# A change to a kernel

A Trainium2 kernel in raw Bass. Each change is traced through the code before it is run; then its result is given, and at the end why.

## The inputs

From the reference program:

~~~python
D_MODEL = 1024
BATCH = 1
SEQ = 1024
DEPTH = 1
D_MIX = D_MODEL
HY_WIDTH = D_MIX // 4
LRU_WIDTH = D_MIX // 4
MLA_HEADS = 8
MLA_V_DIM = (D_MIX - HY_WIDTH - LRU_WIDTH) // MLA_HEADS
MLA_NOPE_DIM = MLA_V_DIM
MLA_ROPE_DIM = MLA_V_DIM // 2
MLA_KV_LORA = 4 * MLA_V_DIM
MLA_Q_LORA = 12 * MLA_V_DIM
ROPE_THETA = 10000.0
Q_BLOCK = 128
HY_ORDER = 2
HY_SHORT_CONV = 3
HY_POS_EMB = 33
HY_FILTER_FFN = 64
HY_FAST_DECAY = 0.3
HY_SLOW_DECAY = 1.5
HY_DECAY_TARGET = 1e-2
LRU_BLOCKS = 4
LRU_BLOCK_WIDTH = LRU_WIDTH // LRU_BLOCKS
LRU_CONV = 4
LRU_C = 8.0
N_EXPERTS = 16
EC_CAPACITY_FACTOR = 2
EXPERT_FF = D_MODEL
EPS = 1e-5
IN_SIZES = [(HY_ORDER + 1) * HY_WIDTH, LRU_WIDTH, LRU_WIDTH, MLA_Q_LORA, MLA_KV_LORA, MLA_ROPE_DIM]
N_IN = sum(IN_SIZES)
IN_SPLITS = [int(v) for v in np.cumsum(IN_SIZES)[:-1]]
kernel_name = "hybrid_hyena_rglru_mla_ecmoe_encoder"
F32 = jnp.float32
~~~

The reference program's inputs, by name, type and shape:

~~~text
x: float32 [1, 1024, 1024]
ln_in_g: float32 [1024]
ln_in_b: float32 [1024]
w_in: float32 [1, 1024, 2336]
hy_conv_w: float32 [1, 3, 768]
hy_conv_b: float32 [1, 768]
hy_ffn_w1: float32 [1, 33, 64]
hy_ffn_b1: float32 [1, 64]
hy_sin_f1: float32 [1, 64]
hy_ffn_w2: float32 [1, 64, 64]
hy_ffn_b2: float32 [1, 64]
hy_sin_f2: float32 [1, 64]
hy_ffn_w3: float32 [1, 64, 1024]
hy_skip: float32 [1, 2, 256]
lru_conv_w: float32 [1, 4, 256]
lru_conv_b: float32 [1, 256]
lru_wa: float32 [1, 2, 4, 64, 64]
lru_ba: float32 [1, 2, 256]
lru_wx: float32 [1, 2, 4, 64, 64]
lru_bx: float32 [1, 2, 256]
lru_lambda: float32 [1, 2, 256]
mla_q_norm_g: float32 [1, 768]
mla_w_uq: float32 [1, 768, 768]
mla_kv_norm_g: float32 [1, 256]
mla_w_ukv: float32 [1, 256, 1024]
group_norm_g: float32 [1, 1024]
w_out: float32 [1, 1024, 1024]
ln_mix_g: float32 [1, 1024]
ln_mix_b: float32 [1, 1024]
router_w: float32 [1, 1024, 16]
exp_w_gate: float32 [1, 16, 1024, 1024]
exp_w_up: float32 [1, 16, 1024, 1024]
exp_w_down: float32 [1, 16, 1024, 1024]
ln_ffn_g: float32 [1, 1024]
ln_ffn_b: float32 [1, 1024]
~~~

## The kernel

This version passes the check below. Parts that the changes do not touch are left out, as marked.

~~~python
import numpy as np
import concourse.bass as bass
from concourse import mybir
from contextlib import ExitStack
F32 = mybir.dt.float32
F32R = mybir.dt.float32r
U32 = mybir.dt.uint32
ALU = mybir.AluOpType
ACT = mybir.ActivationFunctionType
AX = mybir.AxisListType
P = 128
D = 1024
T = 1024
KT = D // P
TT = T // P
HALF = 512
HYW = D // 4
LRW = D // 4
NH, DV, DR = 8, 64, 32
# ... lines 20 to 36 left out
def shape_constants():
# ... lines 38 to 48 left out
    lo, hi = np.log(1e-2) / 1.5, np.log(1e-2) / 0.3
    deltas = np.abs(np.linspace(lo, hi, HYW, dtype=f32))
# ... lines 51 to 69 left out
def encoder(nc, A, out):
    ctx = ExitStack()
    with ctx:
        def sem(name):
            return ctx.enter_context(nc.semaphore(name))
# ... lines 75 to 77 left out
        def mem(at, *dims, p0=0, p1=P):
            n = int(np.prod(dims))
            assert at + n <= WORDS
            return shaped(arena[p0:p1, at:at + n], dims)
# ... lines 82 to 89 left out
        def parts(at, *dims, p1=P):
            n = int(np.prod(dims))
            both = nc.alloc_sbuf_tensor_at(f"split_at_{at}_{dims[-1]}", [P, 2 * n], F32R, offset=ARENA_AT + 4 * at)
            return shaped(both[0:p1, 0:n], dims), shaped(both[0:p1, n:2 * n], dims), shaped(both[0:p1, 0:n].bitcast(F32), dims)
        def bank(b, n=1, p0=0, p1=P):
            return psum[p0:p1, HALF * b:HALF * (b + n)]
        def dram(name, shape):
            return nc.dram_tensor(name, shape, F32, kind="Internal").ap()
        xhat_dram = dram("xhat_scratch", [T, D])
        x1_dram = dram("x1_scratch", [T, D])
        acc_dram = dram("acc_scratch", [T, D])
        ident, ones = mem(0, 128), mem(128, 128)
# ... lines 102 to 126 left out
        xT = mem(9168, KT, T)
# ... lines 128 to 132 left out
        xr_in = mem(46032, 3, D)
# ... lines 134 to 136 left out
        win_w = mem(33744, 3, KT, 256)
# ... lines 138 to 151 left out
        hs = mem(17360, 2, T)
# ... lines 153 to 155 left out
        wq = mem(26576, 6, NH * DV)
        wqr = mem(29648, 6, NH * DR)
        wk, wv = mem(31184, 2, NH * DV), mem(32208, 2, NH * DV)
        cq, ckv = mem(39888, 6, T), mem(46032, 2, T)
        kr = mem(48080, T)
        sq = mem(49104, T)
        yT_hy = mem(50128, 2, T)
        v_at, o_at = mem(9168, TT, NH * DV), mem(27600, TT, NH * DV)
        rot = mem(784, 128)
        qrope, rtmp, rtmp_k = mem(25552, T), mem(52176, T), mem(25552, T)
        q_at = [mem(13264, NH // 2, T, p1=DQ), mem(976, NH // 2, T, p1=DQ)]
        k_at = [mem(19408, NH // 2, T, p1=DV), mem(33744, NH // 2, T, p1=DV)]
        qs = [parts(23504, T, p1=DQ), parts(39888, T, p1=DQ)]
        ks = [parts(37840, T, p1=DQ), parts(41936, T, p1=DQ)]
# ... lines 170 to 181 stand in the diff
        affT = mem(9168, T // 2, p1=NE2)
        WC, WS = 12, 4
        wraw = mem(28624, WC, 4 * HALF)
        wsplit = [parts(12240 + 4096 * i, 4, HALF) for i in range(WS)]
        xe, xeT, hidT = mem(976, 2, D), parts(3024, KT, CAP), parts(7120, KT, CAP)
        sil, hid, ye = mem(5072, 2, HALF), mem(6096, D), mem(9168, 2, D)
        best, idxs = mem(10192, 4, CAP, p1=NE2), mem(10704, CAP, p1=NE2).bitcast(U32)
        pick = mem(10832, 3, NE)
        gff, bff = mem(28624, D), mem(29648, D)
        fin = mem(16336, TT, D)
        fin_rstd = mem(696, TT)
        s_tab, s_par, s_wint, s_fmat = sem("tables_ld"), sem("params_ld"), sem("window_ld"), sem("filter_mats_ld")
        s_x = [sem(f"x_ld{i}") for i in range(3)]
        s_eps, s_parT, s_parc = sem("eps_set"), sem("params_turned"), sem("params_copied")
        s_fmm, s_arg, s_sin, s_f3 = sem("ffn_psum"), sem("sine_arg"), sem("sine_done"), sem("filter_psum")
        s_hw, s_hab = sem("filter_windowed"), sem("filter_folded")
        s_st, s_sd, s_xn, s_xst, s_xp, s_xT = sem("in_stats"), sem("in_root"), sem("in_normed"), sem("xhat_stored"), sem("x_turned"), sem("xT_done")
        s_dft, s_fodd, s_kf = sem("filter_sums_psum"), sem("filter_odd_copied"), sem("spectra_done")
        s_w = [sem(f"w_in_ld{i}") for i in range(3)]
        s_pj, s_pja, s_pjv = sem("proj_psum"), sem("proj_read_act"), sem("proj_read_dve")
        s_ut, s_uta, s_utv = sem("hyena_turned"), sem("hyena_copied_act"), sem("hyena_copied_dve")
        s_dmat = sem("dft_ld")
        s_fold, s_uf, s_yf, s_yfu = sem("folded"), sem("spectrum_psum"), sem("product_done"), sem("product_used")
        s_inv, s_od, s_z = sem("inverse_psum"), sem("odd_copied"), sem("z_done")
        s_hsd, s_hyn, s_hyT, s_hyc = sem("hyena_root"), sem("hyena_normed"), sem("hyena_back_psum"), sem("hyena_out")
        s_zero, s_lw, s_spa, s_spv = sem("zeroed"), sem("lru_w_ld"), sem("softplus_exp"), sem("softplus_done")
# ... lines 208 to 214 stand in the diff
        s_pta, s_ptv, s_pv, s_ov = sem("probsT_act"), sem("probsT_dve"), sem("pv_psum"), sem("o_done")
        s_osd, s_on, s_oT = sem("o_root"), sem("o_normed"), sem("o_turned")
        s_yh, s_yl = sem("mixer_high"), sem("mixer_split")
        s_wo, s_woh, s_wol = [sem(f"w_out_ld{i}") for i in range(2)], sem("w_out_high"), sem("w_out_split")
        s_gb, s_rw, s_gff = sem("gains_ld"), sem("router_w_ld"), sem("ffn_gains_ld")
        s_xh = [sem(f"xhat_ld{i}") for i in range(2)]
        s_res, s_mix, s_mixu, s_mst, s_msd, s_x1 = sem("residual"), sem("mix_psum"), sem("mix_read"), sem("mix_stats"), sem("mix_root"), sem("x1_done")
        s_x1st, s_acst, s_acc = [sem(f"x1_stored{i}") for i in range(2)], [sem(f"acc_stored{i}") for i in range(2)], sem("acc_scaled")
        s_x1p, s_x1ta, s_x1tv, s_lg = sem("x1_turned"), sem("x1T_act"), sem("x1T_dve"), sem("logits")
        s_rm, s_re, s_aff, s_afT = sem("router_max"), sem("router_exp"), sem("affinity"), sem("affinity_turned")
        s_topk, s_idxp, s_idxc = sem("topk_done"), sem("idx_turned"), sem("idx_ready")
        s_wc, s_wcu = [sem(f"expert_w_ld{c}") for c in range(WC)], sem("expert_w_used")
        s_ie, s_xe = sem("expert_idx"), [sem(f"xe_gathered{i}") for i in range(2)]
# ... lines 228 to 246 left out
        def flat(ap3):
            return ap3.rearrange("p a b -> p (a b)")
# ... lines 249 to 256 left out
        N_HY, I_LR, I_LG, I_KV, I_KR, I_CQ = 6, 6, 8, 10, 12, 13
        CHUNKS = [(256 * c, 256) for c in range(5)] + [(KV0, 256), (KR0, DR)] + [(CQ0 + 256 * c, 256) for c in range(3)]
        LAST = [1, 3, 5, 7, 9, 11, 12, 14, 16, 18]
        def chunk_of(i):
            return min(c for c in range(len(CHUNKS)) if LAST[c] >= i)
        def proj_bank(i):
            return 2 * (i % 2) if i < N_HY else 6 if i < I_LG else 4 + 2 * (i % 2)
        def proj_before(i):
            return max([j for j in range(i) if proj_bank(j) == proj_bank(i)], default=None)
        def dve_reads(i):
            return sum(j not in (I_LG, I_LG + 1, I_KR) for j in range(i + 1))
        def act_read(i):
            if i in (I_KV, I_KV + 1):
                return s_sq, i - I_KV + 1
# ... lines 271 to 277 stand in the diff
            return sum(kind != "rope" for kind, _ in HEADS[:u + 1])
        block = ctx.enter_context(nc.Block())
        @block.sync
        def _(sp):
            sp.dma_start(mem(0, 256), A["c_tab"]).then_inc(s_tab, 16)
            for i in range(3):
                sp.dma_start(xr_in[:, i, :], x_tok[:, i, :]).then_inc(s_x[i], 16)
            for at, src in ((C_HYW, A["hy_conv_w"][0].rearrange("k (m p) -> (k m) p", p=P)),
                            (C_HYB, A["hy_conv_b"][0].rearrange("(m p) -> m p", p=P)),
                            (C_LRW, A["lru_conv_w"][0].rearrange("k (m p) -> (k m) p", p=P)),
                            (C_LRB, A["lru_conv_b"][0].rearrange("(m p) -> m p", p=P)),
                            (C_BA, A["lru_ba"][0].rearrange("k (m p) -> (k m) p", p=P)),
                            (C_BX, A["lru_bx"][0].rearrange("k (m p) -> (k m) p", p=P)),
# ... lines 291 to 330 left out
            for dst, name, n_k, d0 in ((wq, "mla_w_uq", 6, 0), (wqr, "mla_w_uq", 6, DV), (wk, "mla_w_ukv", 2, 0), (wv, "mla_w_ukv", 2, DV)):
                w = dst.shape[2] // NH
                for k in range(n_k):
                    src = A[name][0, P * k:P * k + P, :].rearrange("p (h n) -> p h n", h=NH)[:, :, d0:d0 + w]
                    sp.dma_start(dst[:, k, :].rearrange("p (h n) -> p h n", h=NH), src).then_inc(s_mw, 16)
# ... lines 336 to 348 left out
            sp.wait_ge(s_qkl, 4)
            for k in range(KT):
                if k >= 2:
                    sp.wait_ge(s_wol, k - 1)
                sp.dma_start(wout_in[:, k % 2, :], A["w_out"][0, P * k:P * k + P, :]).then_inc(s_wo[k % 2], 16)
            sp.wait_ge(s_pv, NH * TT)
            for dst, src in ((gin, A["ln_in_g"]), (bin_, A["ln_in_b"]), (gmix, A["ln_mix_g"][0]), (bmix, A["ln_mix_b"][0])):
                sp.dma_start(dst, src.partition_broadcast(P)).then_inc(s_gb, 16)
            for i in range(2):
                sp.dma_start(xres[:, i, :], xh_tok[:, i, :]).then_inc(s_xh[i], 16)
# ... lines 359 to 361 left out
                if c < 8:
                    half, kind, k = c // 4, ("exp_w_gate", "exp_w_up")[c % 4 // 2], c % 2
                else:
                    half, kind, k = c % 2, "exp_w_down", (c - 8) // 2
                w = A[kind][0]
                w = w[e] if isinstance(e, int) else w[bass.ds(e, 1)].rearrange("a k n -> (a k) n")
                src = w[HALF * k:HALF * k + HALF, HALF * half:HALF * half + HALF]
                sp.dma_start(wraw[:, c].rearrange("p (k n) -> p k n", k=4), rows(src)).then_inc(s_wc[c], 16)
            load_chunk(0, 0)
            for i in range(TT):
                sp.wait_ge(s_x1, i + 1)
                sp.dma_start(x1_tok[:, i, :], x1t[:, i % 2, :]).then_inc(s_x1st[i % 2], 16)
                if i + 2 < TT:
# ... lines 375 to 386 stand in the diff
                    sp.wait_ge(s_wlo, WC * e + (c + 1 - WC))
                    load_chunk(e, c)
            sp.wait_ge(s_wlo, WC * (NE - 1) + 1)
            for dst, name in ((gff, "ln_ffn_g"), (bff, "ln_ffn_b")):
                sp.dma_start(dst, A[name][0].partition_broadcast(P)).then_inc(s_gff, 16)
            sp.wait_ge(s_sc, 16 * NE)
            for i in range(TT):
                sp.dma_start(fin[:, i, :], acc_tok[:, i, :]).then_inc(s_fx[i], 16)
            for i in range(TT):
                sp.wait_ge(s_fo, i + 1)
                sp.dma_start(out_tok[:, i, :], fin[:, i, :]).then_inc(s_out, 16)
            sp.wait_ge(s_out, 16 * TT)
        @block.gpsimd
        def _(pool):
            link = links(pool, s_pool)
            pool.memset(eps, EPS).then_inc(s_eps, 1)
            for nt in range(8):
# ... lines 404 to 408 left out
                pool.tensor_tensor(hf[:, nt, 1, :], fwd, bwd, ALU.subtract).then_inc(s_hab, 1)
# ... lines 410 to 413 left out
            for i in range(TT):
                res = xres[:, i % 2, :]
# ... lines 416 to 438 left out
            for c in range(WS):
                _, lo, hi = wsplit[c]
                pool.wait_ge(s_whi, c + 1)
                pool.tensor_tensor(flat(lo), wraw[:, c], flat(hi), ALU.subtract).then_inc(s_wlo, 1)
# ... lines 443 to 450 left out
            with pool.Fori(0, (NE - 4) // 4) as group:
                for i in range(2, 6):
                    finish(4 * group + i, i % 4, True)
# ... lines 454 to 460 left out
        def _(act):
# ... lines 462 to 471 left out
            def x_copy(i):
                act.wait_ge(s_xp, i + 1)
                src = bank(4 + 2 * (i % 2), 2)
                for k in range(KT):
# ... lines 476 to 494 left out
            for jt in range(4):
# ... lines 496 to 498 left out
                a(fodd[:, 0, :], bank(4 * (jt % 2) + 1), ACT.Copy).then_inc(s_fodd, 1)
                a(fodd[:, 1, :], bank(4 * (jt % 2) + 3), ACT.Copy).then_inc(s_fodd, 1)
            def hy_copy(m):
                act.wait_ge(s_ut, 2 * m + 1)
                a(g_hy[:, m // 2, :, 0, P * (m % 2):P * (m % 2) + P],
                  bank(4).rearrange("p (i c) -> p i c", i=4), ACT.Copy).then_inc(s_uta, 1)
# ... lines 505 to 514 left out
            def odd_copies(o):
                for i in range(4):
# ... lines 517 to 519 left out
                    a(odd, bank(i)[:, HYW:], ACT.Copy).then_inc(s_od, 1)
# ... lines 521 to 537 left out
            for c in range(2):
                act.wait_ge(s_hyT, c + 1)
                a(yT_hy[:, c, HALF:T], bank(2 * c), ACT.Copy)
                a(yT_hy[:, c, HALF - 1::-1], bank(2 * c + 1), ACT.Copy).then_inc(s_hyc, 1)
# ... lines 542 to 565 left out
            squares(I_KV, 0)
            gates(0)
            squares(I_KV + 1, 1)
            gates(1)
            rms_root(rb, 2, KVL)
            act.wait_ge(s_pj, I_KR + 1)
            act.wait_ge(s_zero, 2)
            a(kr[DV:DQ, :], bank(proj_bank(I_KR), 2, DV, DQ), ACT.Copy).then_inc(s_pja, 1)
            gates(2)
            squares(I_CQ, 2)
            squares(I_CQ + 1, 3)
            gates(3)
            for c in range(2, 6):
# ... lines 579 to 587 stand in the diff
                a(sq, hs[:, c, :], ACT.Square).then_inc(s_sq, 1)
            rms_root(rb_lru, 10, LRW)
            def heads_copy(u):
                act.wait_ge(s_hp, u + 1)
                kind, i = HEADS[u]
                if kind == "rope":
                    if i:
                        act.wait_ge(s_qro, 1)
                    dst, src = qrope, bank(heads_bank(u), 2)
                else:
                    at = (k_at if kind == "key" else q_at)[i // 2]
                    dst, src = at[0:DV, 2 * i % 4, :], bank(heads_bank(u), 2, 0, DV)
                a(dst, src, ACT.Copy).then_inc(s_hpa, 1)
            def head_high(h, part):
                if h >= 2:
                    act.wait_ge(s_qk, TT * (h - 1))
                if part == 0:
                    a(qs[h % 2][0][0:DQ, :], q_at[h // 4][:, h % 4, :], ACT.Copy).then_inc(s_qkh, 1)
                else:
                    a(ks[h % 2][0][0:DV, :], k_at[h // 4][:, h % 4, :], ACT.Copy).then_inc(s_qkh, 1)
            def rotary_high(slot):
                a(ks[slot][0][DV:DQ, :], kr[DV:DQ, :], ACT.Copy).then_inc(s_qkh, 1)
            def probs_copy(n):
                act.wait_ge(s_tr, 2 * n + 1)
                if n >= 2:
                    act.wait_ge(s_pv, n - 1)
                a(pT[:, n % 2, 0:HALF], bank(4), ACT.Copy).then_inc(s_pta, 1)
            for u in range(len(HEADS)):
# ... lines 616 to 623 left out
            act.wait_ge(s_hp, len(HEADS))
            act.wait_ge(s_hpa, len(HEADS))
            act.wait_ge(s_hpv, dve_heads(len(HEADS) - 1))
            act.wait_ge(s_qro, 2)
            for n in range(NH * TT):
                h, qt = divmod(n, TT)
                act.wait_ge(s_nm, n + 1)
                if n >= 2:
                    act.wait_ge(s_tr, 2 * (n - 1))
                a(p_at[:, n % 2, :], bank(2 * (n % 2), 2), ACT.Exp, scale=SCALE, bias=nm[:, n % 2:n % 2 + 1],
                  accum_out=rsum[:, n % 4:n % 4 + 1]).then_inc(s_exp, 1)
                if n >= 1:
                    probs_copy(n - 1)
                if n == 0:
                    rotary_high(1)
                if h + 1 < NH and qt in (1, 3):
                    head_high(h + 1, qt // 2)
                if n in WOUT_AT:
# ... lines 642 to 657 stand in the diff
                if t < TT:
                    act.wait_ge(s_ov, NH * TT - TT + t + 1)
                    link(a(o_sq, o_at[:, t, :], ACT.Square, accum_out=ass[:, t:t + 1]))
                    a(asd[:, t:t + 1], ass[:, t:t + 1], ACT.Sqrt, scale=1.0 / (NH * DV), bias=eps).then_inc(s_osd, 1)
                if t:
                    y_copy(t - 1)
            def router_exp(i):
                act.wait_ge(s_rm, i + 1)
                a(aff[:, i % 4, 32 * (i // 4):32 * (i // 4) + NE], bank(6)[:, NE * (i % 2):NE * (i % 2) + NE], ACT.Exp, bias=rmx[:, i % 2:i % 2 + 1],
                  accum_out=rsm[:, i % 2:i % 2 + 1]).then_inc(s_re, 1)
            for i in range(TT + 2):
                if i < TT:
                    act.wait_ge(s_mst, i + 1)
                    a(sd[:, i % 2:i % 2 + 1], mv[:, i % 2, 1:2], ACT.Sqrt, bias=eps).then_inc(s_msd, 1)
                    act.wait_ge(s_x1, i + 1)
# ... lines 673 to 679 stand in the diff
                if 1 <= i <= TT:
                    act.wait_ge(s_x1p, 2 * i - 1)
                    if i >= 3:
                        act.wait_ge(s_lg, i - 2)
                    a(x1T[(i - 1) % 2][:, 0:HALF], bank(4), ACT.Copy).then_inc(s_x1ta, 1)
                if i >= 2:
                    router_exp(i - 2)
            def high(e, c):
                act.wait_ge(s_wc[c], 16 * e + 16)
                if not (isinstance(e, int) and WC * e + c < WS):
                    act.wait_ge(s_wcu, WC * e + (c + 1 - WS))
                a(flat(wsplit[c % WS][0]), wraw[:, c], ACT.Copy).then_inc(s_whi, 1)
            def turned(dst, b, bank_, event, n, done):
                act.wait_ge(event, n)
                a(flat(dst[0])[:, HALF * b:HALF * b + HALF], bank(bank_), ACT.Copy).then_inc(done, 1)
            def expert(e, slot, first, last):
                for c in range(WC):
                    ahead = c + WS - 1
                    if (ahead < WC or not last) and not (first and slot == 0 and ahead < WS):
                        high(e + ahead // WC, ahead % WC)
                    if c in (1, 5):
                        act.wait_ge(s_wcu, WC * e + (c + 1))
# ... lines 702 to 706 left out
                    if c == 10:
                        act.wait_ge(s_wcu, WC * e + 11)
                        if not first:
                            act.wait_ge(s_sc, 16 * e - 16)
                        a(ye[:, slot, 0:HALF], bank(6), ACT.Copy, scale=gate_e[:, slot:slot + 1]).then_inc(s_yea, 1)
# ... lines 712 to 728 left out
            for i in range(TT):
# ... lines 730 to 733 left out
                a(fin[:, i, :], fin[:, i, :], ACT.Copy, scale=fin_rstd[:, i:i + 1]).then_inc(s_fn, 1)
        @block.tensor
        def _(pe):
            mm = pe.matmul
            def x_turn(i):
# ... lines 739 to 741 left out
                for k in range(KT):
                    ins = pe.transpose(bank(4 + 2 * (i % 2), 2)[:, P * k:P * k + P], xr_in[:, i % 3, P * k:P * k + P], ident)
# ... lines 744 to 748 left out
            pe.transpose(bank(0)[:, 0:N_PAR], prow, ident[0:N_PAR, 0:N_PAR]).then_inc(s_parT, 1)
            pe.transpose(bank(1, p1=FFN)[:, 0:4], frow, ident[0:4, 0:4]).then_inc(s_parT, 1)
# ... lines 751 to 780 left out
            def project(i):
                c = chunk_of(i)
                c0, w = PROJ[i]
                at = c0 - CHUNKS[c][0]
                p0 = DV if i == I_KR else 0
                pe.wait_ge(s_w[c % 3], 16 * (c // 3 + 1))
                before = proj_before(i)
                if before is not None:
                    pe.wait_ge(*act_read(before))
                    pe.wait_ge(s_pjv, dve_reads(before))
                for k in range(KT):
                    for j in range(2):
                        ins = mm(bank(proj_bank(i) + j, 1, p0, p0 + w), win_w[:, c % 3, k, at:at + w], xT[:, k, HALF * j:HALF * j + HALF],
                                 start=(k == 0), stop=(k == KT - 1))
                ins.then_inc(s_pj, 1)
            def hy_turn(m):
                pe.wait_ge(s_pjv, m + 1)
                for half in range(2):
                    if m:
                        pe.wait_ge((s_uta, s_utv)[half], m)
                    for i in range(4):
                        t0 = HALF * half + P * i
                        ins = pe.transpose(bank(4 + half)[:, P * i:P * i + P], u_hy[:, m, t0:t0 + P], ident)
                    ins.then_inc(s_ut, 1)
            pe.wait_ge(s_kf, 16)
            for m in range(N_HY):
                project(m)
# ... lines 808 to 839 left out
            project(I_LR)
            conv(1)
            pe.wait_ge(s_yf, 16)
            for i in range(I_LR + 1, I_KV):
                project(i)
            pe.wait_ge(s_hyn, 1)
            for c in range(2):
                for half in range(2):
                    for i in range(4):
                        ins = pe.transpose(bank(2 * c + half)[:, P * i:P * i + P], zbuf[:, i, half, P * c:P * c + P], ident)
                ins.then_inc(s_hyT, 1)
            def gates(q):
                d, c = divmod(q, 2)
# ... lines 853 to 860 left out
                        ins = mm(bank(g), lruw[:, 4 * d + 2 * g + c, :], xr[:, c, HALF * j:HALF * j + HALF], start=True, stop=True)
                    ins.then_inc(s_gmm, 1)
            def sum_squares(n, first, last):
                if n == 2 or n == 8:
                    pe.wait_ge(s_rsd, 1 if n == 2 else 2)
                pe.wait_ge(s_sq, n + 1)
                for j in range(2):
                    ins = mm(bank(2 + j), ones, sq[:, HALF * j:HALF * j + HALF], start=first, stop=last)
                ins.then_inc(s_ssq, 1)
            project(I_KV)
            gates(0)
            project(I_KV + 1)
            sum_squares(0, True, False)
# ... lines 874 to 879 stand in the diff
            pe.wait_ge(s_gact, 6)
# ... lines 881 to 887 stand in the diff
            gates(3)
            for c in range(2, 6):
                project(I_CQ + c)
                sum_squares(1 + c, False, False)
            sum_squares(7, False, True)
            pe.wait_ge(s_mw, 16 * 16)
            pe.wait_ge(s_rb, 1)
# ... lines 895 to 901 stand in the diff
            sum_squares(8, True, False)
            sum_squares(9, False, True)
            for u, (kind, i) in enumerate(HEADS):
                if u == 0:
                    pe.wait_ge(*act_read(len(PROJ) - 1))
                    pe.wait_ge(s_pjv, dve_reads(len(PROJ) - 1))
                if u >= 2:
                    pe.wait_ge(s_hpa, u - 1)
                    pe.wait_ge(s_hpv, dve_heads(u - 2))
                if kind == "rope" and i == 0:
                    pe.wait_ge(s_rb, 2)
                w, src, n_k = {"key": (wk, ckv, 2), "query": (wq, cq, 6), "rope": (wqr, cq, 6)}[kind]
                for k in range(n_k):
                    for j in range(2):
                        ins = mm(bank(heads_bank(u) + j), w[:, k, P * i:P * i + P], src[:, k, HALF * j:HALF * j + HALF], start=(k == 0), stop=(k == n_k - 1))
                ins.then_inc(s_hp, 1)
                if u and HEADS[u - 1][0] == "rope":
                    r = HEADS[u - 1][1]
                    pe.wait_ge(s_hpa, u)
                    if r:
                        pe.wait_ge(s_qro, r)
                    else:
                        pe.wait_ge(s_rsd, 3)
                    for j in range(2):
                        ins = mm(bank(2 + j), rot, qrope[:, HALF * j:HALF * j + HALF], start=True, stop=True)
                    ins.then_inc(s_krm, 1)
            def scores(n):
# ... lines 929 to 936 stand in the diff
                    pe.wait_ge(s_exp, n - 1)
                q, k = qs[h % 2], ks[h % 2]
                for j in range(2):
                    out_, qc, kc = bank(2 * (n % 2) + j), slice(P * qt, P * qt + P), slice(HALF * j, HALF * j + HALF)
                    mm(out_, q[0][0:DQ, qc], k[0][0:DQ, kc], start=True, stop=False)
                    mm(out_, q[0][0:DQ, qc], k[1][0:DQ, kc], start=False, stop=False)
                    ins = mm(out_, q[1][0:DQ, qc], k[0][0:DQ, kc], start=False, stop=True)
                ins.then_inc(s_qk, 1)
            def probs_turn(n):
                pe.wait_ge(s_exp, n + 1)
                if n == 0:
                    pe.wait_ge(s_hpa, len(HEADS))
                    pe.wait_ge(s_hpv, dve_heads(len(HEADS) - 1))
                for b in range(2):
                    if n:
                        pe.wait_ge((s_pta, s_ptv)[b], n)
                    for k in range(4):
                        ins = pe.transpose(bank(4 + b)[:, P * k:P * k + P], p_at[:, n % 2, HALF * b + P * k:HALF * b + P * k + P], ident)
                    ins.then_inc(s_tr, 1)
            def pv(n):
# ... lines 957 to 960 left out
                    pe.wait_ge(s_ov, n)
                for k in range(KT):
                    ins = mm(bank(7)[:, DV * (n % 2):DV * (n % 2) + DV], pT[:, n % 2, P * k:P * k + P], v_at[:, k, DV * h:DV * h + DV],
                             start=(k == 0), stop=(k == KT - 1))
                ins.then_inc(s_pv, 1)
            scores(0)
            N = NH * TT
            for n in range(N):
                h, qt = divmod(n, TT)
                if n + 1 < N:
                    scores(n + 1)
                probs_turn(n)
# ... lines 973 to 984 stand in the diff
                for b in range(2):
                    if i:
                        pe.wait_ge((s_x1ta, s_x1tv)[b], i)
                    for k in range(4):
                        ins = pe.transpose(bank(4 + b)[:, P * k:P * k + P], x1t[:, i % 2, HALF * b + P * k:HALF * b + P * k + P], ident)
                    ins.then_inc(s_x1p, 1)
            def logits(i):
                pe.wait_ge(s_x1ta, i + 1)
                pe.wait_ge(s_x1tv, i + 1)
                if i == 0:
                    pe.wait_ge(s_rw, 16)
                if i:
                    pe.wait_ge(s_re, i)
                for k in range(KT):
# ... lines 999 to 1008 stand in the diff
                        high, low = y[k][0][:, P * i:P * i + P], y[k][1][:, P * i:P * i + P]
                        for j in range(2):
                            out_, cols = bank(2 * (i % 2) + j), slice(HALF * j, HALF * j + HALF)
                            mm(out_, high, wout[k][0][:, cols], start=(k == 0), stop=False)
                            mm(out_, high, wout[k][1][:, cols], start=False, stop=False)
                            ins = mm(out_, low, wout[k][0][:, cols], start=False, stop=(k == KT - 1))
                    ins.then_inc(s_mix, 1)
                if 1 <= i <= TT:
                    x1_turn(i - 1)
                if 2 <= i <= TT + 1:
                    logits(i - 2)
            pe.wait_ge(s_aff, TT)
            for i in range(4):
                ins = pe.transpose(bank(7, p1=NE2)[:, P * i:P * i + P], aff[:, i, :], ident)
            ins.then_inc(s_afT, 1)
            pe.wait_ge(s_topk, 1)
            for i in range(4):
                ins = pe.transpose(bank(4)[:, NE2 * i:NE2 * i + NE2], best[:, i, :], ident[0:NE2, 0:NE2])
            ins.then_inc(s_idxp, 1)
            def xe_turn(e, slot, b, bank_):
                if b == 0:
                    pe.wait_ge(s_xe[slot], 16 if isinstance(e, int) and e < 2 else 8 * e + (16 if slot == 0 else 8))
                for k in range(4):
                    ins = pe.transpose(bank(bank_)[:, P * k:P * k + P], xe[:, slot, HALF * b + P * k:HALF * b + P * k + P], ident)
                ins.then_inc(s_xep, 1)
            def hid_turn(e, b):
# ... lines 1035 to 1037 left out
                for k in range(4):
                    ins = pe.transpose(bank(4)[:, P * k:P * k + P], hid[:, HALF * b + P * k:HALF * b + P * k + P], ident)
                ins.then_inc(s_ht, 1)
            def expert(e, slot, last):
                zero = isinstance(e, int) and e == 0
                for c in range(WC):
# ... lines 1044 to 1055 left out
                    pe.wait_ge(s_wlo, WC * e + (c + 1))
                    whi, wlo = wsplit[c % WS][0:2]
                    first, last_k = k0 == 0, k0 + 3
                    for k in range(k0, k0 + 4):
                        mm(bank(out_bank), src[0][:, k, :], whi[:, k % 4, :], start=(k == 0), stop=False)
                        mm(bank(out_bank), src[0][:, k, :], wlo[:, k % 4, :], start=False, stop=False)
                        ins = mm(bank(out_bank), src[1][:, k, :], whi[:, k % 4, :], start=False, stop=(k == KT - 1))
# ... lines 1063 to 1085 left out
        def _(v):
            link = links(v, s_dve)
            stt, tt, ts = v.scalar_tensor_tensor, v.tensor_tensor, v.tensor_scalar
            def sine_args(layer):
                for j in range(2):
# ... lines 1091 to 1094 left out
                    link(ts(n, n, MAGIC, None, ALU.subtract))
# ... lines 1096 to 1098 left out
            def stats(x, st_, mv_):
                v.bn_stats(st_[:, 0:6], x[:, 0:HALF])
                link(v.bn_stats(st_[:, 6:12], x[:, HALF:D]))
                return v.bn_aggr(mv_, st_)
            def norm_rows(x, root, inv, mv_):
                link(v.reciprocal(inv, root))
                return ts(x, x, mv_[:, 0:1], inv, ALU.subtract, ALU.mult)
# ... lines 1106 to 1132 left out
            for jt in range(4):
                b0 = 4 * (jt % 2)
                v.wait_ge(s_fodd, 2 * jt + 2)
                for part in range(2):
                    even, oddp = by_order(bank(b0 + 2 * part)), by_order(fodd[:, part, :])
                    tt(kf[:, :, jt, part, :], even, oddp, ALU.add).then_inc(s_kf, 1)
                    if part == 0:
                        tt(kf[:, :, 4 + jt, part, :], even, oddp, ALU.subtract).then_inc(s_kf, 1)
                    else:
                        tt(kf[:, :, 4 + jt, part, :], oddp, even, ALU.subtract).then_inc(s_kf, 1)
# ... lines 1143 to 1146 left out
            for m in range(N_HY):
# ... lines 1148 to 1150 left out
                lo = reverse(m, 1, HALF)
                stt(u[:, 0:HALF], y[:, HALF - 1:T - 1], w0, u[:, 0:HALF], ALU.mult, ALU.add)
                link(stt(lo, y[:, 0:HALF - 1], w0, lo, ALU.mult, ALU.add))
                lo = reverse(m, 0, HALF)
                stt(u[:, 0:HALF - 1], y[:, HALF + 1:], w2, u[:, 0:HALF - 1], ALU.mult, ALU.add)
                stt(lo, y[:, 1:HALF + 1], w2, lo, ALU.mult, ALU.add).then_inc(s_pjv, 1)
# ... lines 1157 to 1166 left out
            def conv(o, z):
                tt(pm[:, 0], z[:, :, 0, :], z[:, :, 1, :], ALU.add)
                tt(pm[:, 1], z[:, :, 0, :], z[:, :, 1, :], ALU.subtract).then_inc(s_fold, 1)
                tt(tsk.rearrange("p i h c -> p (i h) c"), z.rearrange("p i h c -> p (i h) c"),
                   skipb[:, o, :].unsqueeze(1).to_broadcast([P, 8, HYW]), ALU.mult)
                for f in range(8):
# ... lines 1173 to 1185 left out
                    tt(y[:, 0:HYW], t1[:, 0:HYW], t2[:, 0:HYW], ALU.subtract)
# ... lines 1187 to 1189 left out
                for i in range(4):
# ... lines 1191 to 1194 left out
                    link(tt(s[:, 1, :], s[:, 1, :], odd, ALU.subtract))
# ... lines 1196 to 1226 left out
            def scan(q):
                d, c = divmod(q, 2)
# ... lines 1229 to 1235 left out
                if d == 0:
                    v.tensor_tensor_scan(hs[:, c, :], la_, lx_, 0.0, ALU.mult, ALU.add).then_inc(s_lv, 1)
                else:
                    link(v.tensor_tensor_scan(ld[:, ::-1], la_[:, ::-1], lx_[:, ::-1], 0.0, ALU.mult, ALU.add))
                    v.wait_ge(s_lv, 2 * c + 2)
                    tt(hs[:, c, :], hs[:, c, :], ld, ALU.add).then_inc(s_lv, 1)
                    v.wait_ge(s_lv, 2 * q + 2)
                    tt(hs[:, c, :], hs[:, c, :], gelu[:, c, :], ALU.mult).then_inc(s_hsg, 1)
# ... lines 1244 to 1252 left out
            for c in range(2):
                ins = tt(ckv[:, c, :], ckv[:, c, :], rb, ALU.mult)
            ins.then_inc(s_rb, 1)
            v.wait_ge(s_rope, 48)
            v.wait_ge(s_krm, 1)
            tt(rtmp_k[DV:DQ, :], bank(0, 2, DV, DQ), sin_t[DV:DQ, :], ALU.mult)
            link(tt(kr[DV:DQ, :], kr[DV:DQ, :], cos_t[DV:DQ, :], ALU.mult))
            tt(kr[DV:DQ, :], kr[DV:DQ, :], rtmp_k[DV:DQ, :], ALU.add).then_inc(s_kro, 1)
            v.wait_ge(s_kro, 1)
            scan(2)
            for c in range(6):
                latent(I_CQ + c, cq[:, c, :], par[:, C_QG + c:C_QG + c + 1])
                if c == 1:
# ... lines 1266 to 1280 stand in the diff
                v.wait_ge(s_hp, u + 1)
                v.tensor_copy(at[0:DV, (2 * i + 1) % 4, :], bank(heads_bank(u), 2, DV, P)).then_inc(s_hpv, 1)
            def rope(i):
                v.wait_ge(s_krm, 2 + i)
                tt(rtmp, bank(2, 2), sin_t, ALU.mult)
                link(tt(qrope, qrope, cos_t, ALU.mult))
                for h in range(4):
                    rows_ = slice(DR * h, DR * h + DR)
                    ins = tt(q_at[i][DV:DQ, h, :], qrope[rows_, :], rtmp[rows_, :], ALU.add)
                ins.then_inc(s_qro, 1)
            def head_low(h, part):
                v.wait_ge(s_qkh, (1 if h == 0 else 2 * h + 3) + part)
                if part == 0:
                    _, lo, hi = qs[h % 2]
                    tt(lo[0:DQ, :], q_at[h // 4][:, h % 4, :], hi[0:DQ, :], ALU.subtract).then_inc(s_qkl, 1)
                else:
                    _, lo, hi = ks[h % 2]
                    tt(lo[0:DV, :], k_at[h // 4][:, h % 4, :], hi[0:DV, :], ALU.subtract).then_inc(s_qkl, 1)
            def rotary_low(slot):
                v.wait_ge(s_qkh, 3 + slot)
                _, lo, hi = ks[slot]
                tt(lo[DV:DQ, :], kr[DV:DQ, :], hi[DV:DQ, :], ALU.subtract).then_inc(s_qkl, 1)
            for u, (kind, i) in enumerate(HEADS):
                if kind != "rope":
# ... lines 1305 to 1311 stand in the diff
                        ins = tt(hs[:, c, :], hs[:, c, :], rb_lru, ALU.mult)
                    ins.then_inc(s_rb, 1)
                if u == U_HEAD0 + 1:
                    head_low(0, 0)
                    head_low(0, 1)
                    rotary_low(0)
            def row_max(n):
                v.wait_ge(s_qk, n + 1)
                link(v.tensor_reduce(mx[:, n % 2:n % 2 + 1], bank(2 * (n % 2), 2), AX.X, ALU.max))
                ts(nm[:, n % 2:n % 2 + 1], mx[:, n % 2:n % 2 + 1], -SCALE, None, ALU.mult).then_inc(s_nm, 1)
            def probs_copy(n):
                v.wait_ge(s_tr, 2 * n + 2)
                if n >= 2:
                    v.wait_ge(s_pv, n - 1)
                v.tensor_copy(pT[:, n % 2, HALF:], bank(5)).then_inc(s_ptv, 1)
            def output(n):
                h, qt = divmod(n, TT)
                v.wait_ge(s_pv, n + 1)
                link(v.reciprocal(rinv[:, n % 2:n % 2 + 1], rsum[:, n % 4:n % 4 + 1]))
                ts(o_at[:, qt, DV * h:DV * h + DV], bank(7)[:, DV * (n % 2):DV * (n % 2) + DV], rinv[:, n % 2:n % 2 + 1], None, ALU.mult).then_inc(s_ov, 1)
            N = NH * TT
            for n in range(N):
                h, qt = divmod(n, TT)
                row_max(n)
                if n >= 1:
                    probs_copy(n - 1)
                if n >= 2:
                    output(n - 2)
                if n == 0:
                    rotary_low(1)
                if h + 1 < NH and qt in (2, 4):
                    head_low(h + 1, qt // 2 - 1)
                if n in WOUT_AT:
                    k = WOUT_AT.index(n)
# ... lines 1346 to 1366 stand in the diff
                    link(v.reciprocal(ars[:, t:t + 1], asd[:, t:t + 1]))
                    ts(o_at[:, t, :], o_at[:, t, :], ars[:, t:t + 1], None, ALU.mult).then_inc(s_on, 1)
                if t:
                    y_copy(t - 1)
            def router(i):
                b, b1 = i % 2, i % 2 + 1
                lgt = bank(6)[:, NE * b:NE * b + NE]
                v.wait_ge(s_lg, i + 1)
                v.tensor_reduce(rmx[:, b:b1], lgt, AX.X, ALU.max, negate=True).then_inc(s_rm, 1)
                v.wait_ge(s_re, i + 1)
                link(v.reciprocal(rri[:, b:b1], rsm[:, b:b1]))
                e_ = aff[:, i % 4, 32 * (i // 4):32 * (i // 4) + NE]
                ts(e_, e_, rri[:, b:b1], None, ALU.mult).then_inc(s_aff, 1)
            link(v.memset(aff, 0.0))
            for i in range(TT + 2):
                if i < TT:
                    b = i % 2
                    x = x1t[:, b, :]
# ... lines 1385 to 1390 left out
                    stt(x, xres[:, b, :], ALPHA, bank(2 * b, 2), ALU.mult, ALU.add).then_inc(s_mixu, 1)
# ... lines 1392 to 1395 left out
                    link(stt(x, x, mv[:, b, 0:1], gmix, ALU.subtract, ALU.mult))
# ... lines 1397 to 1426 left out
            link(tt(hi_a, lo_i, hi_i, ALU.subtract))
            link(tt(hi_a, hi_a, first, ALU.mult))
            tt(idx_t, hi_a, hi_i, ALU.add).then_inc(s_idxc, 1)
            def low(e, c):
                v.wait_ge(s_whi, WC * e + (c + 1))
                _, lo, hi = wsplit[c % WS]
                tt(flat(lo), wraw[:, c], flat(hi), ALU.subtract).then_inc(s_wlo, 1)
            def turned(dst, b, bank_, high_done, n, done):
                v.wait_ge(high_done, n)
                h = slice(HALF * b, HALF * b + HALF)
                tt(flat(dst[1])[:, h], bank(bank_), flat(dst[2])[:, h], ALU.subtract).then_inc(done, 1)
            def expert(e, slot, first, last):
                for c in range(WC):
                    ahead = c + WS - 1
                    if (ahead < WC or not last) and not (first and slot == 0 and ahead < WS):
                        low(e + ahead // WC, ahead % WC)
                    if c in (3, 7):
                        f = c // 4
                        v.wait_ge(s_sil, 2 * e + f + 1)
                        v.wait_ge(s_wcu, WC * e + (c + 1))
# ... lines 1447 to 1451 left out
                    if c == 11:
                        v.wait_ge(s_wcu, WC * e + WC)
# ... lines 1454 to 1467 left out
            for i in range(TT):
# ... lines 1469 to 1472 left out
                stt(x, x, mv[:, b, 0:1], gff, ALU.subtract, ALU.mult).then_inc(s_fg, 1)
# ... lines 1474 to 1479 left out
def kernel(**inputs):
# ... lines 1481 to 1490 left out
    out = nc.dram_tensor("out_0", (1, T, D), F32, kind="ExternalOutput").ap()
# ... lines 1492 to 1494 left out
~~~

## The check

Each version is built for the chip and then run in the instruction-level simulator with its race detector on. The run must end, and the outputs must be finite and agree with the reference within bounds. A version can fail by a data race, a semaphore race, a deadlock, NaN or inf, wrong values, a read of memory that it has not written, or a refusal by the build. The simulator fills memory that was never written with NaN and refuses most reads of bytes that still belong to an earlier tile.

## Change 1, to the kernel above

~~~diff
--- before.py
+++ after.py
@@ -170,12 +170,12 @@
         pT, p_at = mem(43984, 2, T), mem(46032, 2, T)
         wout_in = mem(48080, 2, D)
         wout = [parts(at, D) for at in (5072, 7120, 13264, 15312, 19408, 21456, 25552, 31696)]
-        y_hy, y_lru = parts(33744, 2, T), parts(46032, 2, T)
+        y_hy, y_lru = parts(33744, 2, T), parts(976, 2, T)
         y_at = [parts(37840, 2, T), parts(41936, 2, T)]
         gin, bin_ = mem(9168, D), mem(10192, D)
         gmix, bmix = mem(11216, D), mem(12240, D)
         o_sq = mem(52176, HALF)
-        xres, x1t = mem(976, 2, D), mem(3024, 2, D)
+        xres, x1t = mem(46032, 2, D), mem(48080, 2, D)
         x1T = [mem(27600, D), mem(52176, D)]
         rw = mem(24528, KT, NE)
         accb = mem(50128, 2, D)
@@ -208,7 +208,7 @@
         s_gmm, s_gact, s_lact, s_lv, s_hsg = sem("gates_psum"), sem("gates_read"), sem("lru_act"), sem("lru_dve"), sem("lru_gated")
         s_sq, s_ssq, s_rsd, s_rb = sem("squares"), sem("squares_summed"), sem("rms_root"), sem("rms_applied")
         s_mw, s_rope, s_krm, s_kro = sem("mla_w_ld"), sem("rope_ld"), sem("kr_partner_psum"), sem("kr_roped")
-        s_vmm, s_va, s_vv = sem("v_psum"), sem("v_copied_act"), sem("v_copied_dve")
+        s_vmm, s_va = sem("v_psum"), sem("v_copied")
         s_hp, s_hpa, s_hpv = sem("heads_psum"), sem("heads_copied_act"), sem("heads_copied_dve")
         s_qro, s_qkh, s_qkl = sem("queries_roped"), sem("head_high"), sem("head_split")
         s_qk, s_nm, s_exp, s_tr = sem("scores_psum"), sem("neg_max"), sem("exp_done"), sem("probs_turned")
@@ -271,7 +271,9 @@
             return (s_sq, i - I_CQ + 3) if i >= I_CQ else (s_pja, min(i, I_KV) + 1)
         HEADS = [("key", i) for i in range(4)] + [("rope", 0), ("query", 0), ("rope", 1), ("query", 1), ("query", 2), ("query", 3)]
         U_HEAD0 = HEADS.index(("query", 0))
+        N_UNIT = NH * TT
         WOUT_AT = [TT * h + qt for h in range(3, 7) for qt in (5, 7)]
+        GROUPS_AT = [N_UNIT - 7, N_UNIT - 5, N_UNIT - 3, N_UNIT - 2]
         def heads_bank(u):
             return 4 + 2 * (u % 2)
         def dve_heads(u):
@@ -375,12 +377,12 @@
                     sp.wait_ge(s_mixu, i + 1)
                     sp.dma_start(xres[:, i % 2, :], xh_tok[:, i + 2, :]).then_inc(s_xh[i % 2], 16)
             sp.wait_ge(s_mix, TT)
-            for c in range(1, 10):
+            for c in range(1, 8):
                 load_chunk(0, c)
             sp.wait_ge(s_lg, TT)
             for i in range(2):
                 sp.wait_ge(s_acst[i], 16 * TT // 2)
-            for c in (10, 11):
+            for c in range(8, WC):
                 load_chunk(0, c)
             with sp.Fori(1, NE) as e:
                 for c in range(WC):
@@ -579,9 +581,9 @@
                 squares(I_CQ + c, 2 + c)
             act.wait_ge(s_rb, 1)
             rms_root(rb, 8, QL)
-            for t in range(0, TT, 2):
+            for t in range(TT):
                 act.wait_ge(s_vmm, t + 1)
-                a(v_at[:, t, :], bank(0), ACT.Copy).then_inc(s_va, 1)
+                a(v_at[:, t, :], bank(t % 2), ACT.Copy).then_inc(s_va, 1)
             for c in range(2):
                 act.wait_ge(s_hsg, c + 1)
                 act.wait_ge(s_ssq, 8 + c)
@@ -642,16 +644,15 @@
                     k = WOUT_AT.index(n)
                     act.wait_ge(s_wo[k % 2], 16 * (k // 2 + 1))
                     a(wout[k][0], wout_in[:, k % 2, :], ACT.Copy, scale=par[:, C_GN + k:C_GN + k + 1]).then_inc(s_woh, 1)
+                if n in GROUPS_AT:
+                    g, c = divmod(GROUPS_AT.index(n), 2)
+                    act.wait_ge(s_qkl, 2 * NH + 2)
+                    act.wait_ge(s_rb, 3)
+                    a((y_hy, y_lru)[g][0][:, c, :], (yT_hy, hs)[g][:, c, :], ACT.Copy).then_inc(s_yh, 1)
             probs_copy(NH * TT - 1)
-            act.wait_ge(s_qkl, 2 * NH + 2)
-            a(flat(y_hy[0]), flat(yT_hy), ACT.Copy).then_inc(s_yh, 1)
-            act.wait_ge(s_pv, NH * TT)
-            act.wait_ge(s_wol, KT)
-            act.wait_ge(s_rb, 3)
-            a(flat(y_lru[0]), flat(hs), ACT.Copy).then_inc(s_yh, 1)
             def y_copy(t):
                 act.wait_ge(s_oT, t + 1)
-                o4 = bank(t % 2).rearrange("p (c t) -> p c t", c=4)
+                o4 = bank(6 + t % 2).rearrange("p (c t) -> p c t", c=4)
                 a(y_at[0][0][:, :, P * t:P * t + P], o4[:, 0:2, :], ACT.Copy)
                 a(y_at[1][0][:, :, P * t:P * t + P], o4[:, 2:4, :], ACT.Copy).then_inc(s_yh, 1)
             for t in range(TT + 1):
@@ -673,7 +674,7 @@
                     if i >= 2:
                         act.wait_ge(s_acst[i % 2], 16 * (i // 2))
                     else:
-                        act.wait_ge(s_yl, 1)
+                        act.wait_ge(s_yl, 2)
                     a(accb[:, i % 2, :], x1t[:, i % 2, :], ACT.Copy, scale=ALPHA).then_inc(s_acc, 1)
                     act.wait_ge(s_acc, i + 1)
                     act.dma_start(acc_tok[:, i, :], accb[:, i % 2, :]).then_inc(s_acst[i % 2], 16)
@@ -874,6 +875,7 @@
             gates(1)
             sum_squares(1, False, True)
             project(I_KR)
+            project(I_CQ)
             gates(2)
             pe.wait_ge(s_rope, 48)
             pe.wait_ge(*act_read(I_KR))
@@ -881,7 +883,6 @@
             for j in range(2):
                 ins = mm(bank(j), rot, kr[:, HALF * j:HALF * j + HALF], start=True, stop=True)
             ins.then_inc(s_krm, 1)
-            project(I_CQ)
             project(I_CQ + 1)
             sum_squares(2, True, False)
             pe.wait_ge(s_kro, 1)
@@ -895,7 +896,7 @@
             pe.wait_ge(s_gact, 8)
             for t in range(TT):
                 if t >= 2:
-                    pe.wait_ge((s_va, s_vv)[t % 2], t // 2)
+                    pe.wait_ge(s_va, t - 1)
                 for k in range(2):
                     ins = mm(bank(t % 2), ckv[:, k, P * t:P * t + P], wv[:, k, :], start=(k == 0), stop=(k == 1))
                 ins.then_inc(s_vmm, 1)
@@ -929,8 +930,7 @@
                 h, qt = divmod(n, TT)
                 if n == 0:
                     pe.wait_ge(s_qro, 2)
-                    pe.wait_ge(s_va, TT // 2)
-                    pe.wait_ge(s_vv, TT // 2)
+                    pe.wait_ge(s_va, TT)
                 if qt == 0:
                     pe.wait_ge(s_qkl, 3 if h == 0 else 2 * h + 4)
                 if n >= 2:
@@ -973,12 +973,12 @@
                 if n:
                     pv(n - 1)
             pv(N - 1)
-            for t in range(TT):
+            def y_turn(t):
                 pe.wait_ge(s_on, t + 1)
                 if t >= 2:
-                    pe.wait_ge(s_yl, t + 1)
+                    pe.wait_ge(s_yl, 4 + t - 1)
                 for c in range(4):
-                    ins = pe.transpose(bank(t % 2)[:, P * c:P * c + P], o_at[:, t, P * c:P * c + P], ident)
+                    ins = pe.transpose(bank(6 + t % 2)[:, P * c:P * c + P], o_at[:, t, P * c:P * c + P], ident)
                 ins.then_inc(s_oT, 1)
             def x1_turn(i):
                 pe.wait_ge(s_x1, i + 1)
@@ -999,10 +999,12 @@
                     ins = mm(bank(6)[:, NE * (i % 2):NE * (i % 2) + NE], x1T[i % 2][:, P * k:P * k + P], rw[:, k, :], start=(k == 0), stop=(k == KT - 1))
                 ins.then_inc(s_lg, 1)
             pe.wait_ge(s_wol, KT)
-            pe.wait_ge(s_yl, TT + 2)
             y = [(group[0][:, c, :], group[1][:, c, :]) for group in (y_hy, y_lru, *y_at) for c in range(2)]
             for i in range(TT + 2):
+                for t in range(3 * i, min(3 * i + 3, TT)):
+                    y_turn(t)
                 if i < TT:
+                    pe.wait_ge(s_yl, 4 + i + 1)
                     if i >= 2:
                         pe.wait_ge(s_mixu, i - 1)
                     for k in range(KT):
@@ -1266,15 +1268,9 @@
                     scan(3)
             v.wait_ge(s_rsd, 2)
             link(v.reciprocal(rb, rb))
-            def value_copy(t):
-                v.wait_ge(s_vmm, t + 1)
-                v.tensor_copy(v_at[:, t, :], bank(1)).then_inc(s_vv, 1)
             for c in range(6):
-                if c % 2 == 0:
-                    value_copy(c + 1)
                 ins = tt(cq[:, c, :], cq[:, c, :], rb, ALU.mult)
             ins.then_inc(s_rb, 1)
-            value_copy(TT - 1)
             def heads_copy(u):
                 kind, i = HEADS[u]
                 at = (k_at if kind == "key" else q_at)[i // 2]
@@ -1305,7 +1301,7 @@
                     heads_copy(u)
                 if u and HEADS[u - 1][0] == "rope":
                     rope(HEADS[u - 1][1])
-                if u == 1:
+                if u == len(HEADS) - 2:
                     v.wait_ge(s_rsd, 3)
                     link(v.reciprocal(rb_lru, rb_lru))
                     for c in range(2):
@@ -1346,21 +1342,20 @@
                     _, lo, hi = wout[k]
                     v.wait_ge(s_woh, k + 1)
                     stt(lo, wout_in[:, k % 2, :], par[:, C_GN + k:C_GN + k + 1], hi, ALU.mult, ALU.subtract).then_inc(s_wol, 1)
+                if n in GROUPS_AT:
+                    g, c = divmod(GROUPS_AT.index(n), 2)
+                    _, lo, hi = (y_hy, y_lru)[g]
+                    v.wait_ge(s_yh, 2 * g + c + 1)
+                    tt(lo[:, c, :], (yT_hy, hs)[g][:, c, :], hi[:, c, :], ALU.subtract).then_inc(s_yl, 1)
             probs_copy(N - 1)
             output(N - 2)
             output(N - 1)
-            def mixer_low(group, raw, n):
-                v.wait_ge(s_yh, n)
-                _, lo, hi = group
-                tt(flat(lo), flat(raw), flat(hi), ALU.subtract).then_inc(s_yl, 1)
             def y_copy(t):
-                v.wait_ge(s_yh, t + 3)
-                o4 = bank(t % 2).rearrange("p (c t) -> p c t", c=4)
+                v.wait_ge(s_yh, 4 + t + 1)
+                o4 = bank(6 + t % 2).rearrange("p (c t) -> p c t", c=4)
                 for half, (_, lo, hi) in enumerate(y_at):
                     ins = tt(lo[:, :, P * t:P * t + P], o4[:, 2 * half:2 * half + 2, :], hi[:, :, P * t:P * t + P], ALU.subtract)
                 ins.then_inc(s_yl, 1)
-            mixer_low(y_hy, yT_hy, 1)
-            mixer_low(y_lru, hs, 2)
             for t in range(TT + 1):
                 if t < TT:
                     v.wait_ge(s_osd, t + 1)
~~~

### Trace

1. Hunks in order.
- Memory: `y_lru` moves 46032→976; `xres` 976→46032; `x1t` 3024→48080.
- Semaphores: `s_vv` is dropped; `s_va` counts every value tile.
- Constants: `N_UNIT` = 64 and `GROUPS_AT` = [57, 59, 61, 62].
- SP: chunks 1..7 load after `s_mix`, 8..11 after `s_lg` and `s_acst`.
- ACT: copies all eight value tiles from banks 0/1; the mixer-high copies become four pieces inside the attention loop; `y_copy` reads bank 6 + t%2; `accb` waits `s_yl` 2.
- PE: `project(I_CQ)` goes before `gates(2)`; value waits become `s_va, t - 1` and `s_va, TT`; the turn loop becomes `y_turn(t)` on banks 6/7, called three per trip of the mix loop; mix waits `s_yl, 4 + i + 1`.
- DVE: no value copies; the `rb_lru` scaling moves from u = 1 to u = 8; four mixer-low pieces; `y_copy` waits `s_yh, 4 + t + 1`.

2. `y_lru` at 976. `parts(976, 2, T)` takes 2·2048 words, 976..5072, the same words as `q_at[1]`. Could a head query still be read there? ACT waits `s_qkl, 2 * NH + 2` = 18. The producers are 16 `head_low` pieces and two `rotary_low`, so 18 means that every low split is done, and each low split waits for its ACT high copy. `y_hy` at 33744..37840 covers `k_at[1]` under the same wait. drop

3. `xres` at 46032..48080 lies on `p_at`. SP loads it after `sp.wait_ge(s_pv, NH * TT)`; PE turns each `p_at` before its `pv`, and by the Trainium skill's TensorE page matmuls complete in program order, so the reads are finished. `x1t` at 48080..50128 lies on `wout_in`, whose last DVE read is at n = 55 and gives `s_wol` 8; PE waits for that before the turns, and the writer of `x1t` is a later DVE instruction, behind the waits of `y_copy` that follow those turns. `accb` lies on `yT_hy`; DVE has read both halves of it when `s_yl` is 2. These close.

4. Expert chunk c starts at 28624 + 2048c. Chunk 7 ends at 45008, below `xres`. Chunk 8 is 45008..47056, chunk 9 is 47056..49104 and chunk 10 is 49104..51152, so 9 and 10 cover `x1t`. `s_lg` 8 covers the PE reads, `s_acst` the ACT reads. Which wait covers the SP stores `x1_tok[:, i, :] <- x1t[:, i % 2, :]` for i = 6 and 7? The SP stream in the hunk has none on `s_x1st`; a shared queue is not full ordering, as the Trainium skill's DMA page warns. This remains a possible race, provided that the program gets there.

5. Value path. PE tile t ≥ 2 waits `s_va, t - 1`: t = 2 needs copy 0, t = 7 needs copies 0..5, so bank t%2 is free each time. ACT waits `s_vmm, t + 1` and reads bank t%2. `scores(0)` waits `s_va` 8. ACT reaches the loop after `rms_root(rb, 8, QL)`, fed by `sum_squares(7, ...)`, which PE issues before its value loop. No cycle arises, and no printed wait on `s_vv` is left.

6. `project(I_CQ)` is item 13 on banks 6/7. The previous user is item 11, so it waits `s_sq, 2` and `s_pjv` of item 11. ACT gives `s_sq` 2 in `squares(I_KV + 1, 1)`, before its `gates(2)`. `sum_squares(1)` just above already needs that value. The DVE latent for item 11 is in left-out lines; nothing printed makes it depend on `gates(2)`. Bank use closes.

7. The scaling at u = 8 waits `s_rsd, 3`, which ACT gives in `rms_root(rb_lru, ...)` ahead of its head copies. `head_low(0, ..)` at u = 6 does not need it. `s_rb` 3 arrives before the row loop, and ACT's wait for it is at n = 57. The address of `rb_lru` is left out, so its longer life cannot be checked.

8. Group pieces. At n = 57 ACT has passed `s_nm` 58, writes piece 0 and gives `s_yh` 1; DVE waits for 2g+c+1 = 1 and gives `s_yl` 1. The last, n = 62, gives 4 and 4. DVE's `row_max(n)` precedes its wait on the same trip, so the two engines do not block each other.

9. `y_turn` counts. t = 2 waits `s_yl` 5, which is `y_copy(0)`; t = 7 waits 10, which is `y_copy(5)`. `y_copy(t)` on DVE waits `s_yh` 5+t, which ACT gives after `s_oT` t+1. The reuse of banks 6/7 within these turns is covered. The first bank 7 turn waits `s_on` 2, behind `output(N - 1)` on DVE.

10. Could the interleaving on PE block? The PE trips are as follows.
- i = 0: `range(0, 3)` turns 0, 1, 2; `s_yl` 5; mix 0; no `x1_turn`.
- i = 1: `range(3, 6)` turns 3, 4, 5; `s_yl` 6; mix 1; then `if 1 <= i <= TT: x1_turn(i - 1)`, so `x1_turn(0)`, whose first line is `pe.wait_ge(s_x1, i + 1)`, that is `s_x1` ≥ 1.
- i = 2: only here are turns 6 and 7 issued.

11. Who can give `s_x1` 1? The x1 tile starts with DVE's `stt(x, xres[:, b, :], ALPHA, bank(2 * b, 2), ...)` in the DVE loop `for i in range(TT + 2)`. That loop stands after `for t in range(TT + 1)`, which runs `y_copy(0)` to `y_copy(7)`. `y_copy(6)` waits `s_yh, 11`. ACT gives the eleventh increment in its own `y_copy(6)`, after `act.wait_ge(s_oT, 7)`. The seventh `s_oT` is the end of `y_turn(6)`, which PE issues after `x1_turn(0)`.

12. Could another path break this? The line that increments `s_x1` is left out, but any x1 value needs the DVE `stt` into `x1t`, which is behind `y_copy(7)` in the same stream. ACT's part of that stage (`s_mst`, `s_msd`) also stands after ACT's whole `y_copy` loop. PE cannot issue later transposes past a wait in its stream. The cycle closes: PE waits for `s_x1` 1, DVE for `s_yh` 11, ACT for `s_oT` 7, and that needs PE. It depends on no timing.

13. Bank 6 is also the target of `logits(0)` at i = 2, after `y_turn(6)`. It waits `s_x1ta` and `s_x1tv`, which on both engines follow all the `y_copy` calls, so that access would be ordered.

14. Ranking: the cycle of steps 10 to 12 holds on every schedule and stops the run at mix trip 1. The store/load question of step 4 lies beyond it. The forecast is a deadlock, with PE held at `x1_turn(0)`.

Verdict before the run: it deadlocks (chance of passing: 3 in 100).

### Result

The version deadlocked.

~~~text
DeadlockException: Deadlock detected!
simulate(): machine quiescent with 43 timeline(s) still parked — deadlock:
  core 0 I-1479: parked on SemWait { wait: SyncWait { sync_type: semaphore, id: 181, ant_name: Some("o_turned"), wait_mode: sem_ge_imm, wait_value: Some(7), wait_reg: None }, receive_overhead_ns: 8 }
  core 0 I-219: parked on SemWait { wait: SyncWait { sync_type: semaphore, id: 181, ant_name: Some("o_turned"), wait_mode: sem_ge_imm, wait_value: Some(8), wait_reg: None }, receive_overhead_ns: 0 }
  core 0 I-406: parked on SemWait { wait: SyncWait { sync_type: semaphore, id: 191, ant_name: Some("xhat_ld0"), wait_mode: sem_ge_imm, wait_value: Some(32), wait_reg: None }, receive_overhead_ns: 35 }
[cut]
~~~

## Trying a fix

Steps 10 to 12 found this cycle: `o_turned` at 7 is ACT's wait for `y_turn(6)`, stuck behind `x1_turn(0)`. All eight turns must precede it; four per trip supply that and keep the interleaving. Step 4's missing wait, for `s_x1st` at 64, is added too.

~~~diff
--- before.py
+++ after.py
@@ -383,4 +383,5 @@
             for i in range(2):
                 sp.wait_ge(s_acst[i], 16 * TT // 2)
+                sp.wait_ge(s_x1st[i], 16 * TT // 2)
             for c in range(8, WC):
                 load_chunk(0, c)
@@ -1002,5 +1003,5 @@
             y = [(group[0][:, c, :], group[1][:, c, :]) for group in (y_hy, y_lru, *y_at) for c in range(2)]
             for i in range(TT + 2):
-                for t in range(3 * i, min(3 * i + 3, TT)):
+                for t in range(4 * i, min(4 * i + 4, TT)):
                     y_turn(t)
                 if i < TT:
~~~

Trip 0 issues turns 0 to 3, trip 1 turns 4 to 7, before `x1_turn(0)`; `y_turn(7)` needs only `s_yl` 10, from `y_copy(5)`. Each `s_x1st` gets four stores of 16, so 64 is reachable and orders the last reads of `x1t` before chunks 9 and 10. The left-out address of `rb_lru` and waits on the moved buffers remain the risk, since a hidden value error or race could now show. Chance of passing: 82 in 100.

The patched version passed the check.

The pass bears out that four turns per trip break the cycle; the patched version was not run on a chip. The forecast's "needs only `s_yl` 10" is false: `y_turn(7)` also waits `s_on` 8. The added `s_x1st` waits are not proven needed. They give up overlap between the last x1 stores and chunks 8 to 11, of which chunks 8 and 11 do not touch `x1t`.

## Why change 1 failed

An engine cannot issue an instruction past a wait in its own program order, so a producer must stand ahead of any wait on the same engine that depends on it. Before the change the whole turn loop stood ahead of the mix loop, so no x1 wait preceded a turn. A chip would hang too: the Trainium skill's hang page lists an unsatisfiable set of semaphore waits as a cause.

The trace in hindsight. Steps 10 to 12 decided it and hold. Steps 2, 6, 7 and 12 touched left-out lines: other users of 976..5072, the latent for item 11, the address of `rb_lru`, the `s_x1` increment. Step 12 did not need the last of these, since any x1 value passes through the printed `stt`. The patched version keeps the moves of `y_lru`, `xres` and `x1t` and the order of `project(I_CQ)`, and it passed the simulator. Step 4's doubt, chunks 9 and 10 over `x1t` while its last two stores may run, was met by a wait in advance. The failing run stopped before that point, so it does not show whether the check would have objected. Within one queue of one DMA engine a later write comes after an earlier read, but nothing is ordered across engines; the added waits remove the question.

To carry over. When a loop of producers is spread over the trips of another loop on the same engine, list trip by trip which producers are issued before each wait, and check that no wait needs, through any chain of engines, a producer that the same engine issues after it.
